# A change to a kernel

A Trainium2 kernel in Tile. Each change is traced through the code before it is run; then its result is given, and at the end why.

## The inputs

From the reference program:

~~~python
D_MODEL = 1024
BATCH = 1
SEQ = 512
DEPTH = 2
GLA_HEADS = 4
GLA_DK = D_MODEL // 2 // GLA_HEADS
GLA_DV = D_MODEL // GLA_HEADS
GLA_GATE_RANK = 16
GLA_TAU = 16.0
GLA_CHUNK = 64
NSA_HEADS = 16
NSA_GROUPS = 4
NSA_HPG = NSA_HEADS // NSA_GROUPS
NSA_HEAD_DIM = D_MODEL // NSA_HEADS
CMP_BLOCK = 32
CMP_STRIDE = 16
CMP_HIDDEN = 256
SLC_BLOCK = 64
SLC_TOP_N = 16
WINDOW = 512
Q_BLOCK = 128
ROPE_THETA = 500000.0
ROT_DIM = NSA_HEAD_DIM // 4
N_EXPERTS = 16
N_EXPERT_GROUPS = 4
EXPERTS_PER_GROUP = N_EXPERTS // N_EXPERT_GROUPS
TOP_K = 2
D_FF_EXPERT = D_MODEL // 4
DN_ALPHA = (2 * DEPTH) ** 0.25
DN_BETA = (8 * DEPTH) ** -0.25
LN_EPS = 1e-5
NEG = -1e30
BIG = 1e30
N_GLA_LAYERS = (DEPTH + 1) // 2
N_NSA_LAYERS = DEPTH // 2
GLA_IN = 2 * GLA_HEADS * GLA_DK + 2 * GLA_HEADS * GLA_DV + GLA_GATE_RANK
NSA_IN = NSA_HEADS * NSA_HEAD_DIM + 6 * NSA_GROUPS * NSA_HEAD_DIM + 3 * NSA_HEADS
kernel_name = 'hybrid_gla_nsa_moe_deepnorm'
_drawn_inputs = setup_inputs
def setup_inputs(seed: int = 0) -> dict:
    key = jax.random.key(seed)
    ks = jax.random.split(key, 20)
    f32 = jnp.float32
    def nrm(k, shape, scale):
        return jax.random.normal(k, shape, f32) * scale
    D = D_MODEL
    nG, nN = N_GLA_LAYERS, N_NSA_LAYERS
    cmp_in = CMP_BLOCK * NSA_HEAD_DIM
    return {
        'x': nrm(ks[0], (BATCH, SEQ, D), 1.0),
        'gla_w_in': nrm(ks[1], (nG, D, GLA_IN), D ** -0.5),
        'gla_w_gate_up': nrm(ks[2], (nG, GLA_GATE_RANK, GLA_HEADS * GLA_DK), GLA_GATE_RANK ** -0.5),
        'gla_b_gate': nrm(ks[3], (nG, GLA_HEADS * GLA_DK), 0.1),
        'gla_norm_g': 1.0 + nrm(ks[4], (nG, GLA_DV), 0.02),
        'gla_w_out': nrm(ks[5], (nG, GLA_HEADS * GLA_DV, D), DN_BETA * (GLA_HEADS * GLA_DV) ** -0.5),
        'nsa_w_in': nrm(ks[6], (nN, D, NSA_IN), D ** -0.5),
        'nsa_w_cmp_k1': nrm(ks[7], (nN, cmp_in, CMP_HIDDEN), cmp_in ** -0.5),
        'nsa_w_cmp_k2': nrm(ks[8], (nN, CMP_HIDDEN, NSA_HEAD_DIM), CMP_HIDDEN ** -0.5),
        'nsa_w_cmp_v1': nrm(ks[9], (nN, cmp_in, CMP_HIDDEN), cmp_in ** -0.5),
        'nsa_w_cmp_v2': nrm(ks[10], (nN, CMP_HIDDEN, NSA_HEAD_DIM), CMP_HIDDEN ** -0.5),
        'nsa_cmp_pe': nrm(ks[11], (nN, CMP_BLOCK, NSA_HEAD_DIM), 0.1),
        'nsa_w_out': nrm(ks[12], (nN, NSA_HEADS * NSA_HEAD_DIM, D), DN_BETA * (NSA_HEADS * NSA_HEAD_DIM) ** -0.5),
        'moe_w_router': nrm(ks[13], (D, N_EXPERTS), D ** -0.5),
        'moe_b_router': nrm(ks[14], (N_EXPERTS,), 0.01),
        'moe_w_gate': nrm(ks[15], (DEPTH, N_EXPERTS, D, D_FF_EXPERT), D ** -0.5),
        'moe_w_up': nrm(ks[16], (DEPTH, N_EXPERTS, D, D_FF_EXPERT), D ** -0.5),
        'moe_w_down': nrm(ks[17], (DEPTH, N_EXPERTS, D_FF_EXPERT, D), DN_BETA * D_FF_EXPERT ** -0.5),
        'ln_g': 1.0 + nrm(ks[18], (DEPTH, 2, D), 0.02),
        'ln_b': nrm(ks[19], (DEPTH, 2, D), 0.02),
    }
def setup_inputs(seed=0):
    import zlib
    import numpy as np
    out = dict(_drawn_inputs(seed))
    spreads = {}
    factors = {'gla_norm_g': 4.232, 'nsa_cmp_pe': 5.331}
    for name, (base, spread) in spreads.items():
        noise = np.random.default_rng([zlib.crc32(name.encode()), seed]).standard_normal(out[name].shape)
        drawn = base * np.exp(spread * noise) if base else spread * noise
        out[name] = __import__('jax').numpy.asarray(drawn.astype(out[name].dtype))
    for name, factor in factors.items():
        out[name] = (out[name] * factor).astype(out[name].dtype)
    return out
~~~

## The kernel

This version passes the check below. Parts that the changes do not touch are left out, as marked.

~~~python
import math
from contextlib import ExitStack, contextmanager
import concourse.bass as bass
import concourse.tile as tile
from concourse import mybir
from concourse._compat import with_exitstack
from concourse.masks import make_identity
F32 = mybir.dt.float32
F16 = mybir.dt.float16
BF16 = mybir.dt.bfloat16
I32 = mybir.dt.int32
U8 = mybir.dt.uint8
AF = mybir.ActivationFunctionType
OP = mybir.AluOpType
AX = mybir.AxisListType
P = 128
D = 1024
KT = 8
NT = 4
S = 512
WS = 64.0
IWS = 1.0 / WS
ALPHA = 4 ** 0.25
EPS = 1e-5
NE = 16
CAP = 96
SLOTS = NE * CAP
GTOP = 16.0
PUMP = 5
NSA_FIRST = (4, 6, 8, 0)
WCH = 2
NB = 12
NST = 3
NHL = dict(l=4, a=3)
RING = "aaallll"
HS = 16.0
NEG = -1e30
class Trunk:
    def __init__(self, ctx, tc, a, out):
        self.ctx, self.tc, self.nc, self.a, self.out = ctx, tc, tc.nc, a, out
        pool = lambda name, bufs, **kw: ctx.enter_context(tc.tile_pool(name=name, bufs=bufs, **kw))
        self.cst = pool("cst", 1)
        self.wp = pool("wp", 1)
        self.xp = pool("xp", 1)
        self.ps = pool("ps", 8, space=bass.MemoryType.PSUM)
        self.dr = pool("dr", 1, space=bass.MemoryType.DRAM)
        self.ph, self.big, self.na2 = None, None, 0
        self.hl, self.ring, self.unit = dict(l=self.wp), False, 0
        self.queue, self.lazy = [], []
        self.consts()
    @contextmanager
    def phase(self, name, na2=0):
        old = self.ph, self.big, self.na2
        with self.tc.tile_pool(name=name, bufs=1, reuse_waits="tile") as p:
            self.ph = p
            if na2:
                self.big, self.na2 = p, na2
            yield
        self.ph, self.big, self.na2 = old
    def later(self, *fns):
        self.queue.extend(fns)
    def pump(self, n=None):
        for _ in range(len(self.queue)):
            self.queue.pop(0)()
        n = len(self.lazy) if n is None else min(n, len(self.lazy))
        for _ in range(n):
            self.lazy.pop(0)()
    def drain(self):
        while self.queue or self.lazy:
            self.pump()
    def const(self, shape, dt, name):
        return self.cst.tile(shape, dt, name=name, tag=name)
    def bank(self, dt=F32):
        return self.ps.tile([P, 512] if dt == F32 else [P, 1024], dt, name="bank", tag="bank")
    def xtile(self, name):
        return self.xp.tile([P, D], F32, name=name, tag="x", bufs=5)
    def A2(self, name="A2"):
        return self.big.tile([P, D], F32, name=name, tag="A2", bufs=self.na2)
    def row(self, name):
        return self.xp.tile([P, D], F32, name=name, tag="T", bufs=5)
    def xt_tile(self, name="xt"):
        return self.xp.tile([P, 2, KT, P], F16, name=name, tag="T", bufs=5)
    def tmp(self, shape, dt, tag, bufs=2):
        return self.ph.tile(shape, dt, name=tag, tag=tag, bufs=bufs)
    def consts(self):
        nc, a = self.nc, self.a
        self.identf = self.const([P, P], F32, "identf")
        make_identity(nc, self.identf)
        self.ident = self.const([P, P], F16, "ident")
        nc.vector.tensor_copy(self.ident, self.identf)
        self.small = {}
    def load_small(self, group, pool):
        src = self.a["small_" + group]
        sm = pool.tile(list(src.shape), F32, name="small_" + group, tag="small_" + group)
        self.nc.sync.dma_start(sm, src)
        o = 0
        for name, n in SMALL[group]:
            self.small[name] = sm[:, o:o + n]
            o += n
    def bcast(self, name, row, n, pool=None, tag=None):
        t = (pool or self.cst).tile([P, n], F32, name=tag or name, tag=tag or name)
        self.nc.sync.dma_start(t, bass.AP(tensor=row.tensor, offset=row.offset, ap=[[0, P], [1, n]]))
        return t
    def ln_params(self, i):
        r = []
        for n in ("lng", "lnb"):
            row = self.a[n][i:i + 1]
            t = self.xp.tile([P, D], F32, name=n, tag="ln", bufs=2)
            self.nc.sync.dma_start(t, bass.AP(tensor=row.tensor, offset=row.offset, ap=[[0, P], [1, D]]))
            r.append(t)
        return r
    def fetch(self, src, slot=None, eng=None, spare=False):
        if slot is None:
            slot = RING[self.unit % len(RING)] if self.ring else "l"
            self.unit += 1
        if spare:
            st = self.wb.tile([P, 2048], F32, name="wsu", tag="wsu", bufs=NST)
        else:
            st = self.wp.tile([P, 2048], F32, name="wst", tag="wst", bufs=NST)
        (eng or self.nc.sync).dma_start(st, src)
        return st, slot
    def split(self, unit, after=()):
        nc = self.nc
        st, slot = unit
        hl = self.hl[slot].tile([P, 2, 2048], F16, name="wh" + slot, tag="wh" + slot, bufs=NHL[slot])
        with self.behind(*after):
            for c in range(WCH):
                s = slice(c * 2048 // WCH, (c + 1) * 2048 // WCH)
                nc.scalar.activation(hl[:, 0, s], st[:, s], AF.Copy, scale=WS)
                nc.vector.scalar_tensor_tensor(hl[:, 1, s], st[:, s], WS, hl[:, 0, s], op0=OP.mult, op1=OP.subtract)
        return hl[:, 0], hl[:, 1]
    def load_unit(self, src, after=(), slot=None, eng=None, spare=False):
        return self.split(self.fetch(src, slot, eng, spare), after)
    def load_expert(self, e, after=()):
        if e < NE:
            self.W[e] = [self.load_unit(self.a["moe"][self.layer, e, i], after, spare=e > 0 and e % 2 == 0) for i in range(3)]
    def moe_ahead(self, layer):
        self.layer, self.unit, self.ring, self.W = layer, 0, True, {}
        self.load_expert(0)
    @contextmanager
    def behind(self, *ins):
        with ExitStack() as order:
            for i in ins:
                if i is not None:
                    order.enter_context(self.tc.issue_after(i.ins))
            yield
    def split_small(self, src, n, name, pool):
        nc = self.nc
        scale = WS
        hl = pool.tile([P, 2, n], F16, name=name, tag=name)
        nc.scalar.activation(hl[:, 0], src, AF.Copy, scale=scale)
        nc.vector.scalar_tensor_tensor(hl[:, 1], src, scale, hl[:, 0], op0=OP.mult, op1=OP.subtract)
        return hl
    def hilo(self, hi, lo, src):
        self.nc.scalar.activation(hi, src, AF.Copy)
        self.nc.vector.tensor_sub(lo, src, hi)
    def mm3(self, out, terms, hi, lo):
        nc = self.nc
        n = len(terms)
        for i, (l, r) in enumerate(terms):
            nc.tensor.matmul(out, hi(l), hi(r), start=(i == 0), stop=False)
            nc.tensor.matmul(out, hi(l), lo(r), start=False, stop=False)
            nc.tensor.matmul(out, lo(l), hi(r), start=False, stop=(i == n - 1))
    def proj_stationary(self, w, c0, xT):
        nc = self.nc
        ps = self.bank()
        for k in range(KT):
            s = slice(k * 256 + c0, k * 256 + c0 + P)
            nc.tensor.matmul(ps, w[0][:, s], xT[0][:, k, :], start=(k == 0), stop=False)
            nc.tensor.matmul(ps, w[0][:, s], xT[1][:, k, :], start=False, stop=False)
            nc.tensor.matmul(ps, w[1][:, s], xT[0][:, k, :], start=False, stop=(k == KT - 1))
        return ps
    def proj_moving(self, out, w, xt):
        nc = self.nc
        for k in range(KT):
            s = slice(k * 256, (k + 1) * 256)
            nc.tensor.matmul(out, xt[0][:, k], w[0][:, s], start=(k == 0), stop=False)
            nc.tensor.matmul(out, xt[0][:, k], w[1][:, s], start=False, stop=False)
            nc.tensor.matmul(out, xt[1][:, k], w[0][:, s], start=False, stop=(k == KT - 1))
    def load_x(self):
        nc, a = self.nc, self.a
        xT = [self.ph.tile([P, KT, S], F16, name=f"xT{i}", tag="xT", bufs=2) for i in range(2)]
        for k in range(0, KT, 2):
            st = self.wp.tile([P, 2048], F32, name="wst", tag="wst", bufs=NST)
            v = st[:, :1024].rearrange("p (k t) -> p k t", k=2)
            nc.sync.dma_start(st[:, :1024], a["xT"][:, k * S:(k + 2) * S])
            self.hilo(xT[0][:, k:k + 2, :], xT[1][:, k:k + 2, :], v)
        return xT
    def load_x_rows(self):
        self.x = []
        for t in range(NT):
            self.x.append(self.xtile(f"x{t}"))
            self.nc.sync.dma_start(self.x[t], self.a["x"][t * P:(t + 1) * P, :])
    def transpose_split(self, src, name):
        nc = self.nc
        xt = self.xt_tile(name)
        for half in range(2):
            ps = self.bank()
            for j in range(4):
                k = half * 4 + j
                nc.tensor.transpose(ps[:, j * P:(j + 1) * P], src[:, k * P:(k + 1) * P], self.identf)
            v = ps.rearrange("p (k t) -> p k t", k=4)
            self.hilo(xt[:, 0, half * 4:half * 4 + 4], xt[:, 1, half * 4:half * 4 + 4], v)
        return [xt[:, 0], xt[:, 1]]
    def rsqrt(self, v, n, name):
        nc = self.nc
        t = self.tmp([P, 3, n], F32, "rsq" + name, 2)
        y, u = t[:, 0], t[:, 1]
        nc.vector.tensor_scalar(u.bitcast(I32), v.bitcast(I32), 1, None, op0=OP.logical_shift_right)
        nc.vector.tensor_scalar(y.bitcast(I32), u.bitcast(I32), -1.0, float(0x5F3759DF), op0=OP.mult, op1=OP.add)
        for _ in range(3):
            nc.vector.scalar_tensor_tensor(u, y, -0.5, y, op0=OP.mult, op1=OP.mult)
            nc.vector.tensor_mul(u, u, v)
            nc.vector.scalar_tensor_tensor(y, u, 1.5, y, op0=OP.add, op1=OP.mult)
        return y
    def ln_stats(self, r, half):
        if half == 0:
            self.bn = self.tmp([P, 2, 6], F32, "bn", 4)
        self.nc.vector.bn_stats(self.bn[:, half], r[:, half * 512:half * 512 + 512])
    def layer_norm(self, r, lng, lnb):
        nc = self.nc
        V = nc.vector
        st = self.tmp([P, 6], F32, "lnst", 4)
        mean, v, u, z = st[:, 0:1], st[:, 2:3], st[:, 3:4], st[:, 4:5]
        V.bn_aggr(st[:, 0:2], self.bn.rearrange("p a b -> p (a b)"))
        V.tensor_scalar(v, st[:, 1:2], 2.0 ** 26, EPS / (ALPHA * ALPHA) * 2.0 ** 26, op0=OP.mult, op1=OP.add)
        V.tensor_scalar(u.bitcast(I32), v.bitcast(I32), 1, None, op0=OP.logical_shift_right)
        V.tensor_scalar(z.bitcast(I32), u.bitcast(I32), -1.0, float(0x5F3759DF) - 2.0 ** 31, op0=OP.mult, op1=OP.add)
# ... lines 229 to 232 left out
    def ln_final(self, r, lng, lnb, mean, z, b=None):
        nc = self.nc
        V = nc.vector
# ... lines 236 to 246 left out
    def ln_pair(self, r):
        nc = self.nc
        V = nc.vector
        st = self.tmp([P, 6, 2], F32, "lnst2", 2)
        v, u, z, b = (st[:, i] for i in range(2, 6))
        mv = st[:, 0:2].rearrange("p a b -> p (a b)")
        for i in range(2):
            for half in range(2):
# ... lines 255 to 265 left out
    def moe_norm(self, t):
        for half in range(2):
            self.ln_stats(self.x[t], half)
        return self.layer_norm(self.x[t], *self.moe_ln)
    def out_proj_begin(self, w, lng, lnb):
        self.op = w, lng, lnb
        self.oT, self.xT = [None] * NT, [None] * NT
        self.rs = self.xp.tile([P, NT, NE], F32, name="rs", tag="rs", bufs=2)
    def out_proj(self, t, half):
        nc = self.nc
        w, lng, lnb = self.op
        if half == 0:
            self.r = self.xtile(f"r{t}")
        r = self.r
        ps = self.bank()
        for u in range(2):
            self.proj_moving(ps[:, u * 256:(u + 1) * 256], w[half * 2 + u], self.oT[t])
        hs = slice(half * 512, half * 512 + 512)
        nc.vector.scalar_tensor_tensor(r[:, hs], ps, IWS / ALPHA, self.x[t][:, hs], op0=OP.mult, op1=OP.add)
        self.ln_stats(r, half)
        if half == 1:
            self.layer_norm(r, lng, lnb)
            self.x[t] = r
            self.later(lambda: self.finish(t))
    def finish(self, t):
        nc = self.nc
        xt = self.xT[t] = self.transpose_split(self.x[t], f"xt{t}")
        o = self.bank()[:, :NE]
        for k in range(KT):
            s = slice(k * NE, (k + 1) * NE)
            nc.tensor.matmul(o, xt[0][:, k], self.wr[:, 0, s], start=(k == 0), stop=False)
            nc.tensor.matmul(o, xt[0][:, k], self.wr[:, 1, s], start=False, stop=False)
            nc.tensor.matmul(o, xt[1][:, k], self.wr[:, 0, s], start=False, stop=(k == KT - 1))
        self.scored = nc.scalar.activation(self.rs[:, t], o, AF.Tanh, scale=0.5 * IWS)
    def gla(self, xT):
        nc, a = self.nc, self.a
        sm = self.small
        W = a["gla_in"]
# ... lines 304 to 325 left out
        B = lambda name: self.big.tile([P, S], F32, name=name, tag="B", bufs=NB)
        c64 = lambda t: t.rearrange("p (c i) -> p c i", i=64)
        pair = lambda t: t.rearrange("p (a b i) -> p a b i", b=2, i=64)
        E, Z = [], []
        for h in range(4):
            z = self.bank()
            nc.tensor.matmul(z, wgu[:, h * P:(h + 1) * P], gl, start=True, stop=True)
            a2 = self.A2("gate")
            E.append((a2[:, :S], a2[:, S:]))
            Z.append(z)
        def gates():
# ... lines 337 to 346 left out
            for h in range(4):
# ... lines 348 to 350 left out
                d = self.big.tile([P, 16], F32, name=f"dec{h}", tag=f"dec{h}")
# ... lines 352 to 355 left out
        def evac(h, pq, pk):
# ... lines 357 to 373 left out
            def scores():
                s1, s2 = self.bank(), self.bank()
                for p in range(4):
                    ps_ = slice(p * P, (p + 1) * P)
                    nc.tensor.matmul(s1[:, ps_], kk[:, ps_], q[:, ps_], start=True, stop=True)
                for p in range(4):
                    ps_ = slice(p * P, (p + 1) * P)
                    nc.tensor.matmul(s2[:64, ps_], ken[:, p * P:p * P + 64], q[:, ps_],
                                     start=True, stop=True)
                nc.vector.copy_predicated(t.rearrange("p (a i) -> p a i", a=4), msk_b,
                                          s1.rearrange("p (a i) -> p a i", a=4))
# ... lines 385 to 393 left out
        for h in range(4):
            if h % 2 == 0:
                wq[0] = self.load_unit(W[h // 2])
                wq[1] = self.load_unit(W[2 + h // 2])
            pq = self.proj_stationary(wq[0], (h % 2) * P, xT)
            pk = self.proj_stationary(wq[1], (h % 2) * P, xT)
# ... lines 400 to 402 left out
            evac(h, pq, pk)
        wv = [self.load_unit(W[4 + u]) for u in range(2)]
        v = [self.A2("v") for _ in range(NT)]
        gr = [None] * NT
        def vunit(u, tp):
            ps = self.bank()
            for j in range(2):
                self.proj_moving(ps[:, j * 256:(j + 1) * 256], wv[u], xv[tp * 2 + j])
            for j in range(2):
                nc.scalar.activation(v[tp * 2 + j][:, u * 256:(u + 1) * 256],
                                     ps[:, j * 256:(j + 1) * 256], AF.Copy, scale=IWS)
        def runit(u, tp):
            ps = self.bank()
            for j in range(2):
                self.proj_moving(ps[:, j * 256:(j + 1) * 256], wv[4 + u], xv[tp * 2 + j])
            for j in range(2):
                if gr[tp * 2 + j] is None:
                    gr[tp * 2 + j] = self.A2("gr")
                g = gr[tp * 2 + j][:, u * 256:(u + 1) * 256]
                nc.scalar.activation(g, ps[:, j * 256:(j + 1) * 256], AF.Silu, scale=IWS)
                nc.gpsimd.tensor_mul(g, g, ng)
        for u in range(8):
            if u + 2 < 8:
                wv.append(self.load_unit(W[6 + u]))
            for tp in range(2):
                (vunit if u < 4 else runit)(u % 4, tp)
                self.pump()
        return q2, k2T, dec, PT, v, gr
    def gla_out(self, q2, k2T, dec, PT, v, gr):
        nc = self.nc
        st = [None] * 4
        def heads(p):
            sl = slice(p * P, (p + 1) * P)
            og = self.row("og")
            ss = self.tmp([P, 4], F32, "ss", 2)
            pos = []
            for h in range(4):
                hs = slice(h * 256, (h + 1) * 256)
                if h % 2 == 0:
                    pb = self.bank()
                    kb = self.bank() if p < 3 else None
                cs = slice(h % 2 * 256, h % 2 * 256 + 256)
                po = pb[:, cs]
                nc.tensor.matmul(po, PT[h][:, sl], v[p][:, hs], start=True, stop=(p == 0))
                if p:
                    nc.tensor.matmul(po, q2[h][:, sl], st[h], start=False, stop=True)
                if p < 3:
                    pk = kb[:, cs]
                    nc.tensor.matmul(pk, k2T[h][:, sl], v[p][:, hs], start=True, stop=True)
                    ns = self.tmp([P, 256], F32, f"st{h}", 2)
                    if p:
                        nc.vector.scalar_tensor_tensor(ns, st[h], dec[h][:, 8 + p:9 + p], pk, op0=OP.mult, op1=OP.add)
                    else:
                        nc.scalar.copy(ns, pk)
                    st[h] = ns
                jk = self.tmp([P, 256], F16, "jk", 2)
                nc.scalar.activation(jk, po, AF.Square, accum_out=ss[:, h:h + 1])
                pos.append(po)
            nc.vector.tensor_scalar(ss, ss, 1.0 / 256, EPS, op0=OP.mult, op1=OP.add)
            y = self.rsqrt(ss, 4, "g")
            for h in range(4):
                hs = slice(h * 256, (h + 1) * 256)
                nc.vector.scalar_tensor_tensor(og[:, hs], pos[h], y[:, h:h + 1], gr[p][:, hs],
                                               op0=OP.mult, op1=OP.mult)
            return og
        for p in range(4):
            og = heads(p)
            self.pump()
            if p:
                self.out_proj(p - 1, 0)
                self.out_proj(p - 1, 1)
            self.oT[p] = self.transpose_split(og, f"oT{p}")
        self.moe_ahead(0)
        self.out_proj(3, 0)
        self.pump()
        self.out_proj(3, 1)
        self.drain()
    def moe_consts(self):
        nc = self.nc
        ws = self.small["wr"]
        self.wr = self.split_small(ws, KT * NE, "wrs", self.cst)
        br = self.bcast("br", self.a["br"], NE)
        self.brh = br
        g = self.const([P, 4], F32, "iog")
        nc.gpsimd.iota(g, pattern=[[-1, 4]], base=4, channel_multiplier=0, allow_small_or_imprecise_dtypes=True)
        self.grank = g
        b = self.const([P, NE], F32, "ebase")
        nc.gpsimd.iota(b, pattern=[[CAP, NE]], base=0, channel_multiplier=0, allow_small_or_imprecise_dtypes=True)
        self.ebase = b
        self.ones = self.const([P, P], F16, "ones")
        nc.vector.memset(self.ones, 1.0)
        jp = self.const([P, P], F32, "jp")
        nc.gpsimd.iota(jp, pattern=[[1, P]], base=0, channel_multiplier=-1, allow_small_or_imprecise_dtypes=True)
        self.before = self.const([P, P], F16, "before")
        nc.vector.tensor_scalar(self.before, jp, 0.0, None, op0=OP.is_gt)
        self.yslots = self.dr.tile([SLOTS, D], F32, name="yslots")
        self.lower = self.const([P, 4, 4], F32, "lower")
        nc.gpsimd.iota(self.lower, pattern=[[1, 4], [-1, 4]], base=0, channel_multiplier=0,
                       allow_small_or_imprecise_dtypes=True)
        nc.vector.tensor_scalar(self.lower, self.lower, 0.0, None, op0=OP.is_gt)
        self.icap = self.const([P, CAP], F32, "icap")
        nc.gpsimd.iota(self.icap, pattern=[[1, CAP]], base=0, channel_multiplier=0,
                       allow_small_or_imprecise_dtypes=True)
    def route(self):
        nc = self.nc
        T = lambda shape, name, dt=F32: self.tmp(shape, dt, "rt_" + name, 1)
        V = nc.vector
# ... lines 510 to 552 left out
        for u in range(NT):
            nc.tensor.matmul(pc, self.ones, o16[:, u], start=(u == 0), stop=(u == NT - 1))
        pos = pp[:, :NT * NE].rearrange("p (t e) -> p t e", t=NT)
        px = self.tmp([P, NT, NE], F32, "rt_px", 2)
        self.routed = V.tensor_add(px, pos, far)
        for c in range(2):
            V.scalar_tensor_tensor(e4(oh[:, c]), cnt, float(c), ingb, op0=OP.is_equal, op1=OP.mult)
# ... lines 560 to 562 left out
        o2 = oh.rearrange("p c t e -> p c (t e)")
        V.tensor_mul(pr, o2, ov.rearrange("p t e -> p (t e)")[:, None, :].to_broadcast([P, 2, NT * NE]))
        sl = self.tmp([P, 2 * NT], F32, "rt_sl", 1)
        V.tensor_reduce(sl, pr.rearrange("p c (t e) -> p (c t) e", e=NE), axis=AX.X, op=OP.add)
        gi = self.tmp([P, 2 * NT], I32, "rt_gi", 2)
        V.tensor_scalar(gi, sl, float(SLOTS - 1), None, op0=OP.min)
        cm = self.tmp([P, 1], F32, "rt_cm", 1)
        V.tensor_reduce(cm, pc, axis=AX.X, op=OP.max)
        ci = self.tmp([P, 1], I32, "rt_ci", 2)
        V.tensor_copy(ci, cm)
        V.tensor_mul(pr, o2, s.rearrange("p t e -> p (t e)")[:, None, :].to_broadcast([P, 2, NT * NE]))
        gw = self.tmp([P, 2, NT], F32, "rt_gw", 2)
        V.tensor_reduce(gw.rearrange("p c t -> p (c t)"), pr.rearrange("p c (t e) -> p (c t) e", e=NE),
                        axis=AX.X, op=OP.add)
        sm = T([P, NT], "sm")
        V.tensor_add(sm, gw[:, 0], gw[:, 1])
        V.reciprocal(sm, sm)
        V.tensor_mul(gw, gw, sm[:, None, :].to_broadcast([P, 2, NT]))
        V.tensor_scalar(gw, gw, 1.0 / ALPHA, None, op0=OP.mult)
        gm = self.tmp([P, NT, NE], F32, "rt_gm", 2)
        V.tensor_mul(gm, oh[:, 0], gw[:, 0][:, :, None].to_broadcast([P, NT, NE]))
        g2 = T([P, NT, NE], "g2")
        V.tensor_mul(g2, oh[:, 1], gw[:, 1][:, :, None].to_broadcast([P, NT, NE]))
        V.tensor_add(gm, gm, g2)
        fit = T([P, 1], "fit")
        V.tensor_scalar(fit, cm, float(CAP), None, op0=OP.is_le)
        gs = T([P, NT, NE], "gs")
        V.tensor_scalar(gs, gm, fit, None, op0=OP.mult)
        gh = self.tmp([P, NT, NE, 2], F16, "rt_gh", 1)
        V.tensor_copy(gh[..., 0], gs)
        V.tensor_sub(gh[..., 1], gs, gh[..., 0])
        return px, gi, gh, gm, ci
    def moe(self, layer, xT, ahead=()):
        nc, a = self.nc, self.a
        px, gi, gh, gm, ci = self.route()
        xs = []
        for t in range(NT):
            v = self.tmp([P, 2, D], F16, "xs", NT)
            nc.scalar.activation(v[:, 0], self.x[t], AF.Copy)
            nc.gpsimd.tensor_sub(v[:, 1], self.x[t], v[:, 0])
            xs.append(v)
        W, XH, load = self.W, {}, self.load_expert
        def dispatch(e):
            if e >= NE:
                return
            oh = self.tmp([P, NT, CAP], F16, "ohe", 3)
            for t in range(NT):
                (nc.gpsimd if e else nc.vector).tensor_scalar(oh[:, t], self.icap, px[:, t, e:e + 1], None, op0=OP.is_equal)
            xh = self.tmp([P, 2, KT, CAP], F16, "xh", 2)
            for half in range(2):
                ps = self.bank()
                for j in range(4):
                    k = half * 4 + j
                    o = ps[:, j * CAP:(j + 1) * CAP]
                    for t in range(NT):
                        for i in range(2):
                            nc.tensor.matmul(o, xs[t][:, i, k * P:(k + 1) * P], oh[:, t], start=(t == 0 and i == 0),
                                             stop=(t == NT - 1 and i == 1))
                v = ps[:, :4 * CAP].rearrange("p (k c) -> p k c", k=4)
                self.hilo(xh[:, 0, half * 4:half * 4 + 4], xh[:, 1, half * 4:half * 4 + 4], v)
            o = ps[:CAP, 4 * CAP:4 * CAP + 2]
            for t in range(NT):
                nc.tensor.matmul(o, oh[:, t], gh[:, t, e], start=(t == 0), stop=(t == NT - 1))
            g = self.tmp([P, 3], F32, "gslot", 2)
            nc.scalar.activation(g[:CAP, 1:3], o, AF.Copy, scale=IWS / HS, accum_out=g[:CAP, 0:1])
            XH[e] = xh, g[:CAP, 0:1]
        dispatch(0)
        load(1, (self.routed, self.scored))
        load(2, (self.routed, self.scored))
        first = []
        for e in range(NE):
            wg, wu, wd = W.pop(e)
            xh, gs = XH.pop(e)
            hp = self.bank()
            for i, w in enumerate((wg, wu)):
                for fb in range(2):
                    o = hp[:, (2 * i + fb) * CAP:(2 * i + fb + 1) * CAP]
                    for k in range(KT):
                        s = slice(k * 256 + fb * P, k * 256 + fb * P + P)
                        nc.tensor.matmul(o, w[0][:, s], xh[:, 0, k], start=(k == 0), stop=False)
                        nc.tensor.matmul(o, w[1][:, s], xh[:, 0, k], start=False, stop=False)
                        nc.tensor.matmul(o, w[0][:, s], xh[:, 1, k], start=False, stop=(k == KT - 1))
            sg = self.tmp([P, 2 * CAP], F32, "sg", 2)
            nc.scalar.activation(sg, hp[:, :2 * CAP], AF.Silu, scale=IWS)
            h = self.tmp([P, 2 * CAP], F32, "h", 2)
            nc.vector.scalar_tensor_tensor(h, hp[:, 2 * CAP:4 * CAP], HS * IWS, sg, op0=OP.mult, op1=OP.mult)
            hh = self.tmp([P, 2, 2, CAP], F16, "hh", 2)
            h3 = h.rearrange("p (f c) -> p f c", f=2)
            self.hilo(hh[:, 0], hh[:, 1], h3)
            dispatch(e + 1)
            load(e + 3)
            if e == NE - 2:
                first = [self.load_unit(src, slot="l") for src in ahead[:1]]
                ahead = [self.fetch(src, "l") for src in ahead[1:]]
                self.ring = False
            y = self.A2("y")
            for n in range(2):
                py = self.bank()
                for fb in range(2):
                    s = slice(fb * D + n * 512, fb * D + n * 512 + 512)
                    nc.tensor.matmul(py[:CAP], hh[:, 0, fb], wd[0][:, s], start=(fb == 0), stop=False)
                    nc.tensor.matmul(py[:CAP], hh[:, 0, fb], wd[1][:, s], start=False, stop=False)
                    nc.tensor.matmul(py[:CAP], hh[:, 1, fb], wd[0][:, s], start=False, stop=(fb == 1))
                last = nc.scalar.activation(y[:CAP, n * 512:(n + 1) * 512], py[:CAP], AF.Copy, scale=gs)
            nc.scalar.dma_start(self.yslots[e * CAP:(e + 1) * CAP, :], y[:CAP])
        for c, t in ((0, 0), (0, 1), (1, 0), (0, 2), (1, 1), (0, 3), (1, 2), (1, 3)):
            j = c * NT + t
            nc.gpsimd.indirect_dma_start(
                out=self.x[t], out_offset=None, in_=self.yslots[:],
                in_offset=bass.IndirectOffsetOnAxis(ap=gi[:, j:j + 1], axis=0), compute_op=OP.add)
        first += [self.split(u, (last,)) for u in ahead]
        self.dense_moe(layer, xT, gm, ci)
        return first
    def dense_moe(self, layer, xT, gm, ci):
        nc, tc, a = self.nc, self.tc, self.a
        load = nc.values_load(ci[0:1, 0:1], min_val=0, max_val=2 * S)
        with tc.If(load > CAP):
            nc.vector.tensor_scalar(gm, gm, IWS / HS, None, op0=OP.mult)
            with tc.For_i(0, NE, 1) as e:
                wg, wu, wd = (self.load_unit(a["moe"][layer, bass.ds(e, 1), i].rearrange("o p f -> (o p) f"), slot="a")
                              for i in range(3))
                hh = self.A2("dhh").bitcast(F16).rearrange("p (i f s) -> p i f s", i=2, f=2)
                for fb in range(2):
                    ps = []
                    for w in (wg, wu):
# ... lines 688 to 711 left out
    def nsa_consts(self):
        nc = self.nc
        T = lambda shape, name, dt=BF16: self.tmp(shape, dt, name, 1)
# ... lines 715 to 743 left out
    def k_layout(self, kt, kf):
        nc = self.nc
        nc.scalar.copy(kt[..., 0:64], kf)
        nc.vector.tensor_copy(kt[..., 64:128], kt[..., 0:64])
        nc.vector.tensor_sub(kt[..., 128:192], kf, kt[..., 0:64])
    def nsa(self, first):
# ... lines 750 to 752 left out
        T = lambda shape, name, dt=F16, bufs=1: self.tmp(shape, dt, name, bufs)
        PT = lambda shape, name, dt=F16: base.tile(shape, dt, name=name, tag=name, bufs=1)
# ... lines 755 to 757 left out
        self.hl["a"] = self.ctx.enter_context(self.tc.tile_pool(name="wa1", bufs=1, side="right", reuse_waits="tile"))
        with self.phase("nsaa"):
            self.out_proj_begin([self.load_unit(a["nsa_out"][u]) for u in range(4)], *self.ln_params(2))
            self.nsa_attn(T, *n)
        return self.xT
    def nsa_proj(self, first, T, PT):
        nc, a = self.nc, self.a
        sm = self.small
        W = a["nsa_in"]
# ... lines 767 to 773 left out
        V = [[PT([P, 4, 129], f"V{b}{t}") for t in range(NT)] for b in range(2)]
# ... lines 775 to 777 left out
        PE = lambda shape, name, dt=F16: self.ph.tile(shape, dt, name=name, tag="pe", bufs=4)
        pl = {}
        flat = lambda v: v.rearrange("p j h d -> p (j h d)")
        def gates():
            gb = self.bank()
            for t in range(NT):
                o = gb[:, t * 48:(t + 1) * 48]
                for k in range(KT):
                    s = slice(k * 48, (k + 1) * 48)
                    nc.tensor.matmul(o, xt[t][0][:, k], ngw[:, 0, s], start=(k == 0), stop=False)
                    nc.tensor.matmul(o, xt[t][0][:, k], ngw[:, 1, s], start=False, stop=False)
                    nc.tensor.matmul(o, xt[t][1][:, k], ngw[:, 0, s], start=False, stop=(k == KT - 1))
            g1 = gate.rearrange("p t h b -> p (t h b)")
            nc.scalar.activation(g1, gb[:, :NT * 48], AF.Tanh, scale=0.5 * IWS)
            nc.vector.tensor_scalar(g1, g1, 0.5, 0.5, op0=OP.mult, op1=OP.add)
# ... lines 793 to 840 left out
        def compress2(kind):
            h, w2 = hm[kind]
            po = self.bank()[:, :64]
            for b in range(2):
                ws = slice(b * 64, (b + 1) * 64)
                nc.tensor.matmul(po, h[:, b, 0], w2[:, 0, ws], start=(b == 0), stop=False)
                nc.tensor.matmul(po, h[:, b, 0], w2[:, 1, ws], start=False, stop=False)
                nc.tensor.matmul(po, h[:, b, 1], w2[:, 0, ws], start=False, stop=(b == 1))
            of = T([P, 64], "of", F32, 2)
            nc.vector.tensor_scalar(of, po, 0.5 * IWS, None, op0=OP.mult)
            if kind == "v":
                nc.scalar.copy(vc[:, 0:64], of)
# ... lines 853 to 860 left out
            def post():
                pt = self.bank(F16)
                nc.tensor.transpose(pt[:, 0:128], kt[:, 0:128], self.ident)
                nc.tensor.transpose(pt[:70, 128:256], kt[:, 128:198], self.ident)
                nc.scalar.copy(kcA, pt[:, 0:128])
                nc.scalar.copy(kcB[:70], pt[:70, 128:256])
                for g in range(2):
                    maxima(g)
# ... lines 869 to 879 left out
                def post(i, n):
                    pt = self.bank(F16)
                    for jh in range(8):
                        nc.tensor.transpose(pt[:n, jh * P:(jh + 1) * P], kt[:, jh, i * 128:i * 128 + n], self.ident)
                    dst = (kA, kB)[i][b][:n, :, tp * 256:(tp + 1) * 256].rearrange("p g (j k) -> p g j k", j=2)
                    src = pt[:n].rearrange("p (j g k) -> p g j k", j=2, g=4)
                    if i == 0:
                        nc.scalar.copy(dst, src)
                    else:
                        nc.vector.tensor_copy(dst, src)
                self.later(lambda: post(0, 128), lambda: post(1, 70))
            return evac
        def evac_v(b):
            def evac(tp, ps):
                for j in range(2):
                    v = V[b][tp * 2 + j]
                    nc.scalar.activation(v[:, :, 0:64], ps[:, j], AF.Copy, scale=IWS)
                    nc.vector.scalar_tensor_tensor(v[:, :, 65:129], ps[:, j], IWS, v[:, :, 0:64],
                                                   op0=OP.mult, op1=OP.subtract)
                    nc.gpsimd.memset(v[:, :, 64:65], 1.0)
            return evac
        QT = {}
        def evac_q(g):
            def evac(tp, ps):
# ... lines 904 to 912 left out
                def post():
                    pt = self.bank(F16)
                    for j in range(2):
                        for h in range(4):
                            nc.tensor.transpose(pt[:, (j * 4 + h) * P:(j * 4 + h + 1) * P],
                                                QT[g][:, tp * 2 + j, h, 0:128], self.ident)
                    nc.scalar.copy(flat(qA[g][:, tp * 2:tp * 2 + 2]), pt)
                self.later(post)
                if tp == 1 and g > 1:
                    maxima(g)
            return evac
        def maxima(g):
            mm = T([P, 3, NT, 4], "mm", F32, 2)
            def cmp():
                mc = self.bank()
                nc.tensor.matmul(mc.rearrange("p (t h c) -> p t h c", t=NT, h=4), self.identb, self.cmq[:, :, None, :].to_broadcast([P, NT, 4, 32]), start=True, stop=False,
                                 skip_group_check=True)
                for t in range(NT):
                    for h in range(4):
                        c = (t * 4 + h) * 32
                        nc.tensor.matmul(mc[:, c:c + 32], qA[g][:, t, h], kcA[:, g * 32:(g + 1) * 32], start=False,
                                         stop=(t == 3 and h == 3), skip_group_check=True)
                m = mm[:, 2].rearrange("p t h -> p (t h)")
                nc.vector.tensor_reduce(m, mc.rearrange("p (a c) -> p a c", c=32), axis=AX.X, op=OP.max)
                nc.vector.tensor_scalar(m, m, -30000.0, None, op0=OP.max)
            def part(t, b, h1):
                n = (t + 1) * P
                hb = (4, 2, 1, 1)[t]
                for h0 in range(h1, h1 + (4, 4, 2, 2)[t], hb):
                    sc = self.bank()
                    for i in range(hb):
                        o = sc[:, i * n:(i + 1) * n]
                        nc.tensor.matmul(o, qA[g][:, t, h0 + i], kA[b][:, g, :n], start=True, stop=False)
                        nc.tensor.matmul(o[:, n - P:], self.identb, self.mq, start=False, stop=True)
                    nc.vector.tensor_reduce(mm[:, b, t, h0:h0 + hb], sc[:, :hb * n].rearrange("p (h n) -> p h n", h=hb),
                                            axis=AX.X, op=OP.max)
            def fin():
                mt = QT[g][:, :, :, 128:134].rearrange("p t h (b e) -> p b t h e", b=3)
                nc.vector.tensor_scalar(mt[:, :, :, :, 0], mm, -1.0, None, op0=OP.mult)
                nc.vector.scalar_tensor_tensor(mt[:, :, :, :, 1], mm, -1.0, mt[:, :, :, :, 0], op0=OP.mult,
                                               op1=OP.subtract)
            def post(tp):
                pt = self.bank(F16)
                for j in range(2):
                    for h in range(4):
                        c = (j * 4 + h) * P
                        nc.tensor.transpose(pt[:70, c:c + P], QT[g][:, tp * 2 + j, h, 64:134], self.ident)
                nc.scalar.copy(qB[g][:70, tp * 2:tp * 2 + 2].rearrange("p t q -> p (t q)"), pt[:70])
# ... lines 961 to 968 left out
        def project(kind, arg, w, tp):
            ps = self.bank()
            for j in range(2):
                self.proj_moving(ps[:, j * 256:(j + 1) * 256], w, xt[tp * 2 + j])
            self.pump(PUMP)
            evacs[kind](arg)(tp, ps.rearrange("p (j h d) -> p j h d", j=2, d=64))
        ws = first
        xt, last = [None] * NT, None
        def norm(t, last):
            with self.behind(last):
                last = self.moe_norm(t)
            xt[t] = self.transpose_split(self.x[t], f"xt{t}")
            return last
# ... lines 982 to 993 left out
        run = [("q", 1), ("ck", 0), ("ck", 1), ("q", 2), ("q", 3), ("c", "v"), ("v", 0), ("v", 1), ("cv", 0), ("cv", 1)]
        ws = [self.load_unit(srcs[i], eng=nc.gpsimd) for i in range(2)]
        gates()
        for i, r in enumerate(run):
            if i + 2 < len(srcs):
                ws.append(self.load_unit(srcs[i + 2], eng=None if i else nc.gpsimd))
            if r[0] in ("ck", "cv"):
                compress(r[0][1], r[1], ws[i])
# ... lines 1002 to 1006 left out
    def nsa_attn(self, T, kcA, kcB, vc, kA, kB, V, qA, qB, gate):
# ... lines 1008 to 1010 left out
        qb = lambda g, t: qB[g][:70, t]
        def split(hi, lo, src, diag):
            i = cnt[0]
            cnt[0] += 1
            if i % 2:
                nc.scalar.activation(hi, src, AF.Copy)
            else:
                nc.vector.tensor_copy(hi, src)
            (nc.gpsimd if not diag and i % 3 == 0 else nc.vector).tensor_sub(lo, src, hi)
        def cmp_scores(t):
            cs = self.bank()
            nc.tensor.matmul(cs.rearrange("p (h q) -> p h q", h=4), self.identb,
                             self.cmt[:, t][:, None, :].to_broadcast([P, 4, P]), start=True, stop=False,
                             skip_group_check=True)
            for g in range(4):
                gs = slice(g * 32, (g + 1) * 32)
                nc.tensor.matmul(cs[gs], kcA[:, gs], qa(g, t), start=False, stop=False, skip_group_check=True,
                                 tile_position=(0, g * 32))
                nc.tensor.matmul(cs[gs], kcB[:70, gs], qb(g, t), start=False, stop=(g == 3), skip_group_check=True,
                                 tile_position=(0, g * 32))
            pc = T([P, S], "pf", F32, 3)
            nc.scalar.activation(pc, cs, AF.Exp)
            pch = T([P, 2, S], "pch", F16, 2)
            split(pch[:, 0], pch[:, 1], pc, True)
            return pch
        def scores(t, g, b):
            ph = self.wp.tile([P, 4, 2, S], F16, name="ph", tag="wst", bufs=NST)
            for j in range(t, -1, -1):
                st = self.bank()
                js = slice(j * P, (j + 1) * P)
                nc.tensor.matmul(st, kA[b][:, g, js], qa(g, t), start=True, stop=False)
                nc.tensor.matmul(st, kB[b][:70, g, js], qb(g, t), start=False, stop=True)
                pf = T([P, S], "pf", F32, 3)
                nc.scalar.activation(pf, st, AF.Exp)
                if j == t:
                    v = pf.rearrange("p (h q) -> p h q", h=4)
                    nc.gpsimd.affine_select(v, v, pattern=[[0, 4], [1, P]], compare_op=OP.is_ge, fill=0.0,
                                            base=0, channel_multiplier=-1)
                split(ph[:, j, 0], ph[:, j, 1], pf, j == t)
            return ph
        def pv(t, g, b, ph):
            ob = self.bank()
            for h in range(4):
                hs = slice(h * P, (h + 1) * P)
                o0 = ob[:, h * 65:(h + 1) * 65]
                for j in range(t + 1):
                    nc.tensor.matmul(o0, ph[:, j, 0, hs], V[b][j][:, g, 0:65], start=(j == 0), stop=False)
                    nc.tensor.matmul(o0[:, :64], ph[:, j, 0, hs], V[b][j][:, g, 65:129], start=False, stop=False)
                    nc.tensor.matmul(o0, ph[:, j, 1, hs], V[b][j][:, g, 0:65], start=False, stop=(j == t))
            return ob
        def cmp_pv(g, pch):
            gs = slice(g * 32, (g + 1) * 32)
            ob = self.bank()
            for h in range(4):
                hs = slice(h * P, (h + 1) * P)
                o0 = ob[:, h * 65:(h + 1) * 65]
                nc.tensor.matmul(o0, pch[gs, 0, hs], vc[gs, 0:65], start=True, stop=False, tile_position=(g * 32, 0))
                nc.tensor.matmul(o0[:, :64], pch[gs, 0, hs], vc[gs, 65:129], start=False, stop=False,
                                 tile_position=(g * 32, 0))
                nc.tensor.matmul(o0, pch[gs, 1, hs], vc[gs, 0:65], start=False, stop=True, tile_position=(g * 32, 0))
            return ob
        def combine(t, g, i, ob, o):
# ... lines 1073 to 1075 left out
            nc.vector.tensor_mul(cf, cf, gate[:, t, g * 4:(g + 1) * 4, i])
            og = o[:, g * 256:(g + 1) * 256].rearrange("p (h d) -> p h d", h=4)
            v = ob[:, :260].rearrange("p (h d) -> p h d", h=4)[:, :, 0:64]
            cb = cf[:, :, None].to_broadcast([P, 4, 64])
            if i == 0:
                nc.vector.tensor_mul(og, v, cb)
            else:
                tt = T([P, 4, 64], "ott", F32, 2)
                nc.vector.tensor_mul(tt, v, cb)
                nc.gpsimd.tensor_add(og, og, tt)
        order = [(t, g, b) for t in (3, 2, 1, 0) for g in range(4) for b in range(2)]
        pch, o, ph = {}, {}, {}
        def begin(i):
            if i < len(order):
                t, g, b = order[i]
                if g == 0 and b == 0:
                    pch[t] = cmp_scores(t)
                    o[t] = self.row("o")
                ph[i] = scores(t, g, b)
        fill = []
        begin(0)
        for i, (t, g, b) in enumerate(order):
            begin(i + 1)
            if b == 0:
                combine(t, g, 0, cmp_pv(g, pch[t]), o[t])
            combine(t, g, 1 + b, pv(t, g, b, ph.pop(i)), o[t])
            self.pump()
            if fill and i % 2:
                fill.pop(0)()
            if i == len(order) - 5:
                self.moe_ahead(1)
            if g == 3 and b == 1:
                def tr(t=t):
                    self.oT[t] = self.transpose_split(o[t], f"oT{t}")
                fill += [tr, lambda t=t: self.out_proj(t, 0), lambda t=t: self.out_proj(t, 1)]
        for f in fill:
            f()
            self.pump()
        self.drain()
SMALL = {
    "gla": [("gl", 128), ("gbg", 4)],
    "base": [("wr", 128), ("pe", 16), ("rc", 32), ("rs", 32), ("cc", 8), ("cs", 8)],
    "nsa": [("ng", 384), ("w2k", 128), ("w2v", 128)],
}
@with_exitstack
def trunk_kernel(ctx: ExitStack, tc: tile.TileContext, a, out, stage=99):
    nc = tc.nc
    m = Trunk(ctx, tc, a, out)
    for layer in range(2):
        if layer == 0:
            with m.phase("gla", 8):
                with m.phase("glap"):
                    m.load_small("gla", m.ph)
                    xT = m.load_x()
                    m.load_small("base", m.cst)
                    m.moe_consts()
                    g = m.gla(xT)
                m.load_x_rows()
                wa = tc.tile_pool(name="wa0", bufs=1, side="right", reuse_waits="tile")
                m.hl["a"] = wa.__enter__()
                with m.phase("glao"):
                    m.out_proj_begin([m.load_unit(a["gla_out"][u]) for u in range(4)], *m.ln_params(0))
                    m.gla_out(*g)
        else:
            if stage < 2:
                break
            with m.phase("nsa"):
                m.nsa(first)
        if stage >= 2 * layer + 1:
            with tc.tile_pool(name=f"wb{layer}", bufs=1, reuse_waits="tile") as m.wb, m.phase(f"moe{layer}", 3):
                m.moe_ln = m.ln_params(2 * layer + 1)
                first = m.moe(layer, m.xT, () if layer else [a["nsa_in"][u] for u in NSA_FIRST])
        if layer == 0:
            wa.__exit__(None, None, None)
    m.ph = m.cst
    def store(t):
        for h in range(2):
            nc.sync.dma_start(out[t * P:(t + 1) * P, h * 512:h * 512 + 512], m.x[t][:, h * 512:h * 512 + 512])
# ... lines 1154 to 1158 left out
    for t in (0, 2):
        with m.behind(last):
            last, st = m.ln_pair(m.x[t:t + 2])
        m.ln_final(m.x[t], *m.moe_ln, *st[0])
        m.ln_final(m.x[t + 1], *m.moe_ln, *(st[1] if t == 0 else st[1][:2]))
        store(t)
        store(t + 1)
def layout(inputs):
    import numpy as np
    f = {k: np.ascontiguousarray(np.asarray(v)) for k, v in inputs.items()}
    def units(w):
        n = w.shape[1] // 256
        return np.ascontiguousarray(w.reshape(KT, P, n, 256).transpose(2, 1, 0, 3).reshape(n, P, 2048))
    def rows(w):
        return np.ascontiguousarray(w.reshape(-1, P, w.shape[1]).transpose(1, 0, 2).reshape(P, -1))
# ... lines 1174 to 1177 left out
    inv = np.power(np.float32(500000.0), -np.arange(half, dtype=np.float32) * np.float32(2.0 / 16)).astype(np.float32)
    pos = np.arange(S, dtype=np.float32)
    ang = pos[:, None] * inv[None, :]
    ce = np.tile(np.append(np.arange(31) * 16 + 31, 0), 4).astype(np.float32)
    cang = ce[:, None] * inv[None, :]
# ... lines 1183 to 1196 left out
    arrays = {
# ... lines 1198 to 1200 left out
        "lng": f["ln_g"].reshape(4, D), "lnb": f["ln_b"].reshape(4, D),
        "br": f["moe_b_router"].reshape(1, NE), "moe": np.stack([gu(wg), gu(wu), dn], axis=2),
        "nsa_in": units(nw[:, :2560]), "nsa_out": units(f["nsa_w_out"][0]),
        "ck1": c1(f["nsa_w_cmp_k1"][0]), "cv1": c1(f["nsa_w_cmp_v1"][0]),
    }
    return {k: np.ascontiguousarray(v) for k, v in arrays.items()}
def kernel(**inputs):
    import concourse.bacc as _bacc
    from concourse.bass_utils import run_bass_kernel_spmd as _run
    nc = _bacc.Bacc("TRN2", target_bir_lowering=False, num_devices=1)
    arrays = layout(inputs)
    aps = {n: nc.dram_tensor(n, v.shape, mybir.dt.from_np(v.dtype), kind="ExternalInput").ap() for n, v in arrays.items()}
    out = nc.dram_tensor("out", (S, D), F32, kind="ExternalOutput").ap()
    with tile.TileContext(nc) as tc:
        trunk_kernel(tc, aps, out)
    r = _run(nc, [arrays], core_ids=[0])
    return r.results[0]["out"].reshape(1, S, D)
~~~

## The check

Each version is built for the chip and then run in the instruction-level simulator with its race detector on. The run must end, and the outputs must be finite and agree with the reference within bounds. A version can fail by a data race, a semaphore race, a deadlock, NaN or inf, wrong values, a read of memory that it has not written, or a refusal by the build. The simulator fills memory that was never written with NaN and refuses most reads of bytes that still belong to an earlier tile. Tile gives a tile its slot at its first write; tiles of one tag take their slots in the order in which the code first writes them, while other ready work may be reordered; a deadlock over slots is found when the kernel is built.

## Change 1, to the kernel above

~~~diff
--- before.py
+++ after.py
@@ -131,12 +131,16 @@
         return hl[:, 0], hl[:, 1]
     def load_unit(self, src, after=(), slot=None, eng=None, spare=False):
         return self.split(self.fetch(src, slot, eng, spare), after)
-    def load_expert(self, e, after=()):
+    def fetch_expert(self, e):
         if e < NE:
-            self.W[e] = [self.load_unit(self.a["moe"][self.layer, e, i], after, spare=e > 0 and e % 2 == 0) for i in range(3)]
-    def moe_ahead(self, layer):
-        self.layer, self.unit, self.ring, self.W = layer, 0, True, {}
-        self.load_expert(0)
+            self.st[e] = [self.fetch(self.a["moe"][self.layer, e, i], spare=e > 0 and e % 2 == 0) for i in range(3)]
+    def split_expert(self, e, after=()):
+        if e < NE:
+            self.W[e] = [self.split(u, after) for u in self.st.pop(e)]
+    def moe_ahead(self, layer, after=()):
+        self.layer, self.unit, self.ring, self.W, self.st = layer, 0, True, {}, {}
+        self.fetch_expert(0)
+        self.split_expert(0, after)
     @contextmanager
     def behind(self, *ins):
         with ExitStack() as order:
@@ -456,14 +460,16 @@
                         nc.scalar.copy(ns, pk)
                     st[h] = ns
                 jk = self.tmp([P, 256], F16, "jk", 2)
-                nc.scalar.activation(jk, po, AF.Square, accum_out=ss[:, h:h + 1])
+                sq = nc.scalar.activation(jk, po, AF.Square, accum_out=ss[:, h:h + 1])
                 pos.append(po)
             nc.vector.tensor_scalar(ss, ss, 1.0 / 256, EPS, op0=OP.mult, op1=OP.add)
             y = self.rsqrt(ss, 4, "g")
             for h in range(4):
                 hs = slice(h * 256, (h + 1) * 256)
-                nc.vector.scalar_tensor_tensor(og[:, hs], pos[h], y[:, h:h + 1], gr[p][:, hs],
-                                               op0=OP.mult, op1=OP.mult)
+                og_ins = nc.vector.scalar_tensor_tensor(og[:, hs], pos[h], y[:, h:h + 1], gr[p][:, hs],
+                                                        op0=OP.mult, op1=OP.mult)
+            if p == 2:
+                self.mark = og_ins, sq
             return og
         for p in range(4):
             og = heads(p)
@@ -472,7 +478,8 @@
                 self.out_proj(p - 1, 0)
                 self.out_proj(p - 1, 1)
             self.oT[p] = self.transpose_split(og, f"oT{p}")
-        self.moe_ahead(0)
+        self.moe_ahead(0, self.mark)
+        self.fetch_expert(1)
         self.out_proj(3, 0)
         self.pump()
         self.out_proj(3, 1)
@@ -594,6 +601,7 @@
         return px, gi, gh, gm, ci
     def moe(self, layer, xT, ahead=()):
         nc, a = self.nc, self.a
+        self.fetch_expert(2)
         px, gi, gh, gm, ci = self.route()
         xs = []
         for t in range(NT):
@@ -601,7 +609,7 @@
             nc.scalar.activation(v[:, 0], self.x[t], AF.Copy)
             nc.gpsimd.tensor_sub(v[:, 1], self.x[t], v[:, 0])
             xs.append(v)
-        W, XH, load = self.W, {}, self.load_expert
+        W, XH = self.W, {}
         def dispatch(e):
             if e >= NE:
                 return
@@ -627,8 +635,7 @@
             nc.scalar.activation(g[:CAP, 1:3], o, AF.Copy, scale=IWS / HS, accum_out=g[:CAP, 0:1])
             XH[e] = xh, g[:CAP, 0:1]
         dispatch(0)
-        load(1, (self.routed, self.scored))
-        load(2, (self.routed, self.scored))
+        self.split_expert(1, (self.routed, self.scored))
         first = []
         for e in range(NE):
             wg, wu, wd = W.pop(e)
@@ -650,7 +657,8 @@
             h3 = h.rearrange("p (f c) -> p f c", f=2)
             self.hilo(hh[:, 0], hh[:, 1], h3)
             dispatch(e + 1)
-            load(e + 3)
+            self.split_expert(e + 2)
+            self.fetch_expert(e + 3)
             if e == NE - 2:
                 first = [self.load_unit(src, slot="l") for src in ahead[:1]]
                 ahead = [self.fetch(src, "l") for src in ahead[1:]]
@@ -1108,6 +1116,7 @@
                 def tr(t=t):
                     self.oT[t] = self.transpose_split(o[t], f"oT{t}")
                 fill += [tr, lambda t=t: self.out_proj(t, 0), lambda t=t: self.out_proj(t, 1)]
+        self.fetch_expert(1)
         for f in fill:
             f()
             self.pump()
~~~

### Trace

1. Hunks in order.
- `load_expert` becomes `fetch_expert` (three DMAs into tag `wst` or `wsu`, both `bufs=NST`=3, kept in `self.st`) and `split_expert` (tags `wha` with 3 slots, `whl` with 4). `moe_ahead` gains `after`.
- `heads` records `og_ins` (VectorE) and `sq` (ScalarE) of p=2 in `self.mark`.
- `gla_out`: `moe_ahead(0, self.mark)`, then `fetch_expert(1)` (`wst`).
- `moe` opens with `fetch_expert(2)` (`wsu`, pool `wb`).
- The alias `load` goes; only expert 1 is split before the loop, behind `routed` and `scored`.
- Loop: `split_expert(e + 2)`, then `fetch_expert(e + 3)`.
- `nsa_attn`: `fetch_expert(1)` before the final `fill` loop (`wst`, shared with `ph`).

2. Is every `self.st` entry filled before its pop? Entry 0: inside `moe_ahead`. Entry 1: after `moe_ahead`, in both layers. Entry 2: top of `moe`, popped at e=0. Entry e+3: fetched at trip e, popped at trip e+1; trip 12 fetches 15, trip 13 splits it. `W.pop(e)` finds 0, 1 and then e split at trip e-2. `W` aliases `self.W`, which `moe_ahead` rebinds only before `moe` runs. `self.wb` exists when `fetch_expert(2)` runs, since `moe` is called inside the `with ... as m.wb`. No name is missing.

3. Ring letters. `fetch` takes `RING[unit % 7]` and the fetch order is still 0, 1, 2, ... Expert 0: a a a; 1: l l l; 2: l a a; 3: a l l; 4: l l a; 5: a a l; 6: l l l; 7 repeats 0. Does another ring fetch fall between? Between `moe_ahead` and the loop the printed code calls no `load_unit`; the `ahead` units pass `slot="l"`. The letters equal those of the old code.

4. `hl` slots in the old order: expert e+3 was written in code at trip e, with e, e+1, e+2 live, and waited on releases. Now expert e+2 is written at trip e, after the gate/up matmuls of e. Trip 0: expert 2 wants l4 (free), then two a slots, held by wg0 and wu0, whose readers are already coded. Trip 1: expert 3 wants a (wd0, read in trip 0), l, l (wg1, wu1). Trip 2: expert 4 wants l (wd1), l (wg2), a (wu2). In general unit n needs the slot of unit n-7: for expert e+2, units 3e+6..3e+8 follow 3e-1 (wd of e-1), 3e, 3e+1 (wg, wu of e). All are read before the split in code order. No slot cycle arises.

5. Staging slots in the loop. Odd experts use `wst`, even use `wsu`. Trip e fetches e+3, whose tag was last used by e+1, split at trip e-1 (expert 1 before the loop). Trip 0: expert 3 takes `wst` after split 1. Trip 1: expert 4 takes `wsu` after split 2 at trip 0. Trip 12: expert 15 takes `wst` after split 13 at trip 11. Each tag holds three units at most, matching 3 slots.

6. Tail of layer 0. Trip 14: `load_unit(ahead[0])` uses `wst` after split 15 (trip 13), and an l slot. Units 42..44 (expert 14) are a a a, 45..47 (expert 15) l l l. The fourth l slot was unit 41, wd13, read at trip 13, so it frees. The three later fetches take `wst`: two slots from expert 15's staging, one from the just-split unit. Their splits stay behind `last`, and `dense_moe` follows unchanged.

7. Layer 0 early fetch. `fetch_expert(1)` needs the three `wst` slots of expert 0, freed by split 0. Split 0 needs `wha` slots, fresh in `wa0`, and sits behind `mark`. Could `issue_after` close a cycle? `og_ins` and `sq` of p=2 depend on GLA tiles and PSUM banks, not on `wha` or expert staging. The edges point from later-coded instructions to earlier ones. `self.mark` is set at p=2, before `moe_ahead`; both are return values of builders already used that way (`self.routed`, `self.scored`). The `gla_out` weight units were fetched with `ring` False before expert 0, so `wst` order holds.

8. Expert 1's staging now holds all `wst` slots until split 1. Does anything split 1 needs want `wst`? Split 1 needs l slots held by the four out-projection units, released after `out_proj(3, 1)`, and `routed`, `scored`. `out_proj`, `finish`, the printed `route` and `ln_params` use tags `x`, `T`, `ln`, `bank`, `bn`, `lnst`, `rs` and `rt_*`. Lines 510 to 552 of `route` are left out. On the sync queue the three DMAs precede the `ln_params` loads in code; their slot wait ends with split 0, which needs nothing behind them on that queue.

9. Layer 1, where `ph` shares tag `wst`. `moe_ahead(1)` runs at i=27; `ph[28]` was coded by `begin(28)` earlier in that trip. First-write order: ph28, three expert-0 units, ph29, ph30, ph31, then the new three expert-1 units. `begin(32)` makes nothing, so no `ph` follows. Expert 1's units wait for `pv` of 29, 30, 31, all coded before them. The queue has been pumped each trip and the `fill` entries use `T`, `x`, `bank`, `bn` and `lnst`. Expert-0 units free on split 0, `wha` from `wa1`, as before. The old code already wrote these `wst` tiles in this same tag order, since no `wst` tile lay between ph31 and `load(1)`; only the hold starts earlier, and step 8's release chain covers it: `nsa_out` l slots free after `out_proj(0, 1)`, which needs no `wst`.

10. `fetch_expert(2)` at the top of `moe`: pool `wb` is new, opened after the `gla`/`nsa` phases close. Its DMAs wait for the earlier users of those bytes through the pool's release handling, and those users (`gla_out`, attention) need nothing from `wsu`. Could the sync queue block something they need? They are coded earlier, and their own loads stand ahead. The tiles are written by DMA in full (`[P, 2048]`) before `split` reads them.

11. Removed edge: split 2 is no longer behind `routed` and `scored`. Those were queue-order edges only. Its first unit needs an l slot, the fourth in tag order after expert 1's three, which are behind `routed`; the other two need wg0, wu0 released by trip 0's matmuls. Data dependencies stay with Tile: staging read after DMA, `hl` read after split.

12. Space and operands. No new tag, shape or `bufs`; PSUM allocation is untouched. Every moved instruction keeps its engine and operands, and weights `moe[layer, e, i]` map to the same `wg, wu, wd`, with `self.layer` set in `moe_ahead` before each fetch.

13. Weighing. Values are unchanged, and every slot wait traced ends at a reader coded earlier. The riskiest new access is layer 1's `fetch_expert(1)` into `wst` beside `ph`; it is closed by its place after the `order` loop, where `ph.pop(31)` has been consumed and no later `wst` tile precedes `split_expert(1, ...)`. A slot deadlock from scheduler reordering remains a possible, not a shown, fault. The forecast is a pass.

Verdict before the run: it passes the check (chance of passing: 85 in 100).

### Result

The version passed the check.

## Why change 1 passed

A near version deadlocked:

~~~text
DeadlockException: Deadlock detected!
Tile lng_12309 (needed by I-12310, InstDMACopy from kernel.py::109) is waiting for a slot of tag 'ln' of pool 'xp' (bufs=2); all of that tag's slots are held by lnb_9379, lng_9377.
Tile ph_11876 (needed by I-11883, InstActivation from kernel.py::1024) is waiting for a slot of tag 'wst' of pool 'wp' (bufs=3); all of that tag's slots are held by wst_11870, wst_11872, wst_11874.
If the tiles on a line above must be live at the same time, raise bufs= for their tag or give some of them another tag.
  line 1222, in kernel: with tile.TileContext(nc) as tc:
~~~

From that version to this one:

~~~diff
--- before.py
+++ after.py
@@ -142,5 +142,4 @@
         self.fetch_expert(0)
         self.split_expert(0, after)
-        self.fetch_expert(1)
     @contextmanager
     def behind(self, *ins):
@@ -481,4 +480,5 @@
             self.oT[p] = self.transpose_split(og, f"oT{p}")
         self.moe_ahead(0, self.mark)
+        self.fetch_expert(1)
         self.out_proj(3, 0)
         self.pump()
@@ -1117,4 +1117,5 @@
                     self.oT[t] = self.transpose_split(o[t], f"oT{t}")
                 fill += [tr, lambda t=t: self.out_proj(t, 0), lambda t=t: self.out_proj(t, 1)]
+        self.fetch_expert(1)
         for f in fill:
             f()
~~~

The weak place is tag `wst`, which has `bufs=NST`, three slots, and serves both the staging tiles of `fetch` and the `ph` tiles of `scores`. An expert takes three staging tiles, and those of expert 1 stay held until `self.split_expert(1, (self.routed, self.scored))` in `moe`. The rule, from the code and the stated slot order: no tile of that tag that routing depends on may be first written after the fetch.

In the near version `self.fetch_expert(1)` stood inside `moe_ahead`. In `nsa_attn` that runs at `i == len(order) - 5`, which is 27 of 32, with `ph` 29, 30 and 31 still to come. The message shows `ph_11876` waiting for `wst`, held by `wst_11870`, `wst_11872` and `wst_11874`. These are expert 1's units: they are the last three `wst` tiles that the code makes before that `ph`, and expert 0's units are freed by the split inside `moe_ahead`. Their split waits for `routed`, routing needs the attention output, and that needs `ph`. The waiting `lng_12309` is likely a consequence: the held `ln` pair frees only after the stalled `out_proj`. The build found the cycle, so no program was made.

This version calls `self.fetch_expert(1)` after the `order` loop, when every `ph` precedes it in tag order and `pv` has been coded for each. The printed `fill` work uses `T`, `x`, `bank` and the small `bn` and `lnst` tiles, and takes no `wst` tile. In `gla_out` the call follows `moe_ahead` directly, harmless since no printed line writes a `wst` tile before the split. A chip run: not run.

The trace in hindsight. Step 9 decided it: it listed the `wst` order ph28, expert 0, ph29 to ph31, expert 1, and step 13 named that placement as the closing line.

Step 4 opens loosely but holds: where the old `load(e + 3)` stood, `wg` and `wu` of expert e had been read, so `wd` of e and the six units of e+1 and e+2 filled the 3 + 4 = 7 slots of `NHL`, and expert e+3 waited on releases. Its mapping of unit n to n-7 recounts correctly.

Step 8 rested on the left-out part of `route`; step 10 rested on assumed release handling between pools. The pass settles both for this build, and the scheduler doubt of step 13: no slot deadlock was found. It settles nothing about the chip.

To carry over. When a prefetch is moved earlier and takes every slot of a tag, list all later first writes of that tag, under any tile name and at every call site, and check that the prefetch's release does not depend on one of them.
